# A change to a kernel

A Trainium2 kernel in Tile. Each change is traced through the code before it is run; then its result is given, and at the end why.

## The inputs

From the reference program:

~~~python
D_MODEL = 1024
BATCH = 1
SEQ = 1024
DEPTH = 1
N_HEADS = 8
N_KV_GROUPS = 2
GROUP_SIZE = N_HEADS // N_KV_GROUPS
HEAD_DIM = 64
NSA_WIDTH = N_HEADS * HEAD_DIM
KV_WIDTH = N_KV_GROUPS * HEAD_DIM
CMP_STRIDE = 16
CMP_BLOCK = 2 * CMP_STRIDE
CMP_HIDDEN = 256
SEL_BLOCK = 64
SEL_PER_CMP = SEL_BLOCK // CMP_STRIDE
N_SELECT = 16
WINDOW = 512
Q_BLOCK = 128
LRU_WIDTH = 512
LRU_BLOCKS = 8
LRU_BLOCK_DIM = LRU_WIDTH // LRU_BLOCKS
CONV_WIDTH = 4
LRU_C = 8.0
N_BUCKETS = 32
MAX_DISTANCE = 128
N_BRANCHES = 2
EPS = 1e-6
NEG = -1e30
FORCE_SCORE = 1e9
IN_SIZES = (NSA_WIDTH, 6 * KV_WIDTH, NSA_WIDTH, 3 * N_HEADS, LRU_WIDTH, LRU_WIDTH, N_BRANCHES * D_MODEL)
D_IN = NSA_WIDTH + 6 * KV_WIDTH + NSA_WIDTH + 3 * N_HEADS + LRU_WIDTH + LRU_WIDTH + N_BRANCHES * D_MODEL
kernel_name = "hybrid_nsa_rglru_gated_block"
_drawn_inputs = setup_inputs
def setup_inputs(seed: int = 0) -> dict:
    key = jax.random.key(seed)
    ks = jax.random.split(key, 24)
    nrm = lambda k, shape, s: jax.random.normal(k, shape, jnp.float32) * s
    u = jax.random.uniform(ks[17], (LRU_WIDTH,), jnp.float32, 0.9, 0.999)
    sig = u ** (1.0 / LRU_C)
    lru_lambda = jnp.log(sig) - jnp.log1p(-sig)
    return {
        "x": nrm(ks[0], (BATCH, SEQ, D_MODEL), 1.0),
        "norm_gain": 1.0 + nrm(ks[1], (D_MODEL,), 0.1),
        "w_in": nrm(ks[2], (D_MODEL, D_IN), D_MODEL ** -0.5),
        "q_norm_gain": 1.0 + nrm(ks[3], (HEAD_DIM,), 0.1),
        "k_norm_gain": 1.0 + nrm(ks[4], (3, HEAD_DIM), 0.1),
        "cmp_pe": nrm(ks[5], (2, CMP_BLOCK, HEAD_DIM), 0.5),
        "cmp_w1": nrm(ks[6], (2, CMP_BLOCK * HEAD_DIM, CMP_HIDDEN), (CMP_BLOCK * HEAD_DIM) ** -0.5),
        "cmp_b1": nrm(ks[7], (2, CMP_HIDDEN), 0.02),
        "cmp_w2": nrm(ks[8], (2, CMP_HIDDEN, HEAD_DIM), CMP_HIDDEN ** -0.5),
        "rel_bias": nrm(ks[9], (N_BUCKETS, N_HEADS), 0.5),
        "conv_w": nrm(ks[10], (CONV_WIDTH, LRU_WIDTH), CONV_WIDTH ** -0.5),
        "conv_b": nrm(ks[11], (LRU_WIDTH,), 0.02),
        "lru_wa": nrm(ks[12], (LRU_BLOCKS, LRU_BLOCK_DIM, LRU_BLOCK_DIM), LRU_BLOCK_DIM ** -0.5),
        "lru_ba": nrm(ks[13], (LRU_WIDTH,), 0.02),
        "lru_wx": nrm(ks[14], (LRU_BLOCKS, LRU_BLOCK_DIM, LRU_BLOCK_DIM), LRU_BLOCK_DIM ** -0.5),
        "lru_bx": nrm(ks[15], (LRU_WIDTH,), 0.02),
        "lru_lambda": lru_lambda,
        "w_proj_a": nrm(ks[18], (NSA_WIDTH, D_MODEL), NSA_WIDTH ** -0.5),
        "w_proj_b": nrm(ks[19], (LRU_WIDTH, D_MODEL), LRU_WIDTH ** -0.5),
        "w_out": nrm(ks[20], (D_MODEL, D_MODEL), D_MODEL ** -0.5),
    }
def setup_inputs(seed=0):
    import zlib
    import numpy as np
    out = dict(_drawn_inputs(seed))
    spreads = {}
    factors = {'q_norm_gain': 8.0,
     'k_norm_gain': 8.0,
     'cmp_b1': 8.0,
     'rel_bias': 3.438,
     'lru_ba': 64.0,
     'lru_bx': 43.839}
    for name, (base, spread) in spreads.items():
        noise = np.random.default_rng([zlib.crc32(name.encode()), seed]).standard_normal(out[name].shape)
        drawn = base * np.exp(spread * noise) if base else spread * noise
        out[name] = __import__('jax').numpy.asarray(drawn.astype(out[name].dtype))
    for name, factor in factors.items():
        out[name] = (out[name] * factor).astype(out[name].dtype)
    return out
~~~

## The kernel

This version passes the check below. Parts that the changes do not touch are left out, as marked.

~~~python
from contextlib import ExitStack
import numpy as np
import concourse.bass as bass
import concourse.tile as tile
from concourse import mybir
from concourse.masks import make_identity
FT = mybir.dt.float32
FR = mybir.dt.float32r
AF = mybir.ActivationFunctionType
OP = mybir.AluOpType
AX = mybir.AxisListType
PSUM = bass.MemoryType.PSUM
DRAM = bass.MemoryType.DRAM
S = 1024
DM = 1024
NT = S // 128
NH = 8
HD = 64
EPS = 1e-6
NEG = -1e30
NF = 383
NB = 71
NROW = NF + 16 * NB
NTILE = 12
NEV = 5
F_MIN = 0.9
LAT = 12.0
F_PREP = 1.3
F_JOB = 1.3
F_LEAD = 4.0
def f(ap):
    return ap.bitcast(FT)
def fr(ap):
    return ap.bitcast(FR)
def build(tc, A, out, dbg=None):
    with ExitStack() as ctx:
        _build(ctx, tc, A, out, dbg)
def _build(ctx, tc, A, out, dbg):
    nc = tc.nc
    dbg = dbg or {}
    V, C, G, T = nc.vector, nc.scalar, nc.gpsimd, nc.tensor
    dma = nc.sync.dma_start
    def pool(name, bufs=1, space=None):
        st = ctx.enter_context(ExitStack())
        kw = {"space": space} if space else {}
        return st, st.enter_context(tc.tile_pool(name=name, bufs=bufs, **kw))
    _, K = pool("const")
    _, ST = pool("stream")
    _, PS = pool("psum", 1, PSUM)
    _, DR = pool("dram", 1, DRAM)
    def ps_s():
        return PS.tile([128, 1024], FT, name="ps_s", bufs=2)
    def ps_t():
        return PS.tile([128, 512], FT, name="ps_t", bufs=2)
    def ps_o():
        return PS.tile([128, 512], FT, name="ps_o", bufs=1)
    def ps_f():
        return PS.tile([128, 512], FT, name="ps_f", bufs=1)
    def ta(dt=FT):
        return K.tile([128, S], dt, name="t", bufs=NTILE)
    def te():
        return K.tile([128, 512], FT, name="ev", bufs=NEV)
    def mm3(o, lh, ll, rh, rl, first, last):
        T.matmul(o, lh, rh, start=first, stop=False)
        T.matmul(o, lh, rl, start=False, stop=False)
        T.matmul(o, ll, rh, start=False, stop=last)
    def wload(raw_ap):
        raw = ST.tile([128, 1024], FT, name="w_raw", bufs=2)
        dma(raw, raw_ap)
        return raw
    def wsplit(raw, k, into=None):
        if into is None:
            into = [ST.tile([128, 1024], FR, name=n, bufs=2) for n in ("w_hi", "w_lo")]
        hi, lo = into
        C.activation(hi, raw, AF.Copy)
        G.tensor_tensor(out=lo, in0=raw, in1=f(hi), op=OP.subtract)
        return [x.rearrange("p (k n) -> p k n", k=k) for x in (hi, lo)]
    def wtile(raw_ap, k, into=None):
        return wsplit(wload(raw_ap), k, into)
    def rsq(o, ss, n, p, w):
        G.tensor_scalar(out=o, in0=ss, scalar1=1.0 / n, scalar2=EPS, op0=OP.mult, op1=OP.add)
        G.tensor_tensor(out=o, in0=o, in1=nhalf[0:p, 0:w], op=OP.pow)
    ident = K.tile([128, 128], FT, name="ident")
    make_identity(nc, ident)
    gain = K.tile([128, 8], FT, name="gain")
    dma(gain, A["gain"])
    hT_h = K.tile([128, 8, S], FR, name="big_h")
    hT_l = K.tile([128, 8, S], FR, name="big_l")
    nhalf = K.tile([128, 8], FT, name="nhalf")
    V.memset(nhalf, -0.5)
    ssq = K.tile([128, 8], FT, name="ssq")
    rstd = K.tile([128, 8], FT, name="rstd")
    for half in range(2):
        xs = []
        for b in range(4):
            tb = half * 4 + b
            xt = ta()
            (dma if b % 2 else nc.scalar.dma_start)(xt, A["x"][tb * 128:(tb + 1) * 128, :])
            sq = ta()
            C.activation(sq, xt, AF.Square, accum_out=ssq[:, tb:tb + 1])
            rsq(rstd[:, tb:tb + 1], ssq[:, tb:tb + 1], DM, 128, 1)
            V.tensor_scalar(out=xt, in0=xt, scalar1=rstd[:, tb:tb + 1], scalar2=None, op0=OP.mult)
            xs.append(xt)
        for kc in range(8):
# ... lines 105 to 111 left out
    ident_r = K.tile([128, 128], FR, name="ident_r")
    V.tensor_copy(ident_r, ident)
    kcT = K.tile([128, 2, 2, 64], FR, name="kcT")
    vcc = K.tile([64, 2, 2, 64], FR, name="vcc")
    kgain = K.tile([128, 3, 64], FT, name="kgain")
    gq = K.tile([128, 64], FT, name="gq")
    dma(kgain, A["kgain"].rearrange("(o a) d -> o a d", o=1).to_broadcast([128, 3, 64]))
    dma(gq, A["qgain"].rearrange("(o d) -> o d", o=1).to_broadcast([128, 64]))
    gains = K.tile([128, 6, 64], FT, name="gains")
    V.tensor_scalar(out=gains[:, 0:4], in0=gq[:, None, :].to_broadcast([128, 4, 64]), scalar1=HD ** -0.5,
                    scalar2=None, op0=OP.mult)
    V.tensor_copy(gains[:, 4:6], kgain[:, 1:3])
    w4 = K.tile([128, 128], FT, name="w4")
    dma(w4, A["w4"])
    bias = K.tile([128, NH, 256], FT, name="bias")
    cbias = K.tile([128, NH, 64], FT, name="cbias")
    bg = K.tile([128, NT, 24], FT, name="bg")
    def chunk_half(o, wh, wl, half):
        t = slice(half * 512, (half + 1) * 512)
        for kc in range(8):
            mm3(o, wh[:, kc], wl[:, kc], hT_h[:, kc, t], hT_l[:, kc, t], kc == 0, kc == 7)
    def chunk(c):
        wh, wl = wtile(A["w_in"][c], 8)
        s = ps_s()
        for half in range(2):
            chunk_half(s[:, half * 512:(half + 1) * 512], wh, wl, half)
        return s
    rows_t = DR.tile([NH, NROW], FT, name="rows")
    rows = rows_t[:, :]
    rel = K.tile([32, NH], FT, name="rel")
    dma(rel, A["rel"])
    for c0 in range(0, NROW, 512):
# ... lines 144 to 148 left out
        o = ps_o()
        T.matmul(o[0:NH, :w], rel, hot, start=True, stop=True)
        V.tensor_tensor(out=neg, in0=o[0:NH, :w], in1=neg, op=OP.add)
        dma(rows_t[:, c0:c0 + w], neg)
    for q in range(2):
        raw = ta().rearrange("p (h j) -> p h j", h=4)
        dma(raw, bass.AP(tensor=rows.tensor, offset=rows.offset + 4 * q * NROW, ap=[[1, 128], [NROW, 4], [1, 256]]))
        V.tensor_copy(bias[:, q * 4:(q + 1) * 4], raw[:, :, ::-1])
    raw = ta()[:, 0:512].rearrange("p (h j) -> p h j", h=8)
    for h in range(NH):
        dma(raw[:, h], bass.AP(tensor=rows.tensor, offset=rows.offset + h * NROW + NF,
                               ap=[[1, 8], [NB, 16], [1, 64]]))
    V.tensor_copy(cbias, raw[:, :, ::-1])
    lp = K.tile([128, 8, 4], FT, name="lp")
    dma(lp, A["lru_p"])
    conv_w, conv_b, ba, bx, lam = lp[:, 0:4, :], lp[:, 4, :], lp[:, 5, :], lp[:, 6, :], lp[:, 7, :]
    vw = lambda t: t.rearrange("p (w n e) -> p w n e", w=2, n=4)
    gw_raw, gw_h, gw_l = vw(ta()), vw(ta(FR)), vw(ta(FR))
    G.memset(gw_raw, 0.0)
    for b in range(2):
        r = slice(b * 64, (b + 1) * 64)
        dma(gw_raw[r, :, :, r], A["lru_w"][r])
    C.activation(gw_h, gw_raw, AF.Copy)
    V.tensor_tensor(out=gw_l, in0=gw_raw, in1=f(gw_h), op=OP.subtract)
    cw2 = K.tile([128, 2, 2, 64], FT, name="cw2")
    dma(cw2, A["cw2"])
    cb1 = K.tile([128, 2, 2], FT, name="cb1")
    dma(cb1, A["cb1"])
    pe = K.tile([128, 2, 16], FT, name="pe")
    dma(pe, A["pe"])
    y = K.tile([128, 8, 4], FT, name="spt")
    V.tensor_scalar(out=y[:, 0], in0=lam, scalar1=-1.0, scalar2=None, op0=OP.mult)
    V.tensor_tensor(out=y[:, 1], in0=lam, in1=y[:, 0], op=OP.min)
    C.activation(y[:, 2], y[:, 1], AF.Exp)
    V.tensor_scalar(out=y[:, 3], in0=y[:, 2], scalar1=2.0, scalar2=None, op0=OP.add)
    V.reciprocal(y[:, 3], y[:, 3])
    V.tensor_tensor(out=y[:, 3], in0=y[:, 3], in1=y[:, 2], op=OP.mult)
    V.tensor_tensor(out=y[:, 4], in0=y[:, 3], in1=y[:, 3], op=OP.mult)
    V.memset(y[:, 5], 1.0 / 19)
    for n in (17, 15, 13, 11, 9, 7, 5, 3, 1):
        V.tensor_tensor(out=y[:, 5], in0=y[:, 5], in1=y[:, 4], op=OP.mult)
        V.tensor_scalar(out=y[:, 5], in0=y[:, 5], scalar1=1.0 / n, scalar2=None, op0=OP.add)
    V.tensor_tensor(out=y[:, 5], in0=y[:, 5], in1=y[:, 3], op=OP.mult)
    V.tensor_scalar(out=y[:, 6], in0=y[:, 0], scalar1=0.0, scalar2=0.5, op0=OP.max, op1=OP.mult)
    V.tensor_tensor(out=y[:, 5], in0=y[:, 5], in1=y[:, 6], op=OP.add)
    m8sp = K.tile([128, 4], FT, name="m8sp")
    V.tensor_scalar(out=m8sp, in0=y[:, 5], scalar1=-16.0, scalar2=None, op0=OP.mult)
    yb = DR.tile([4, 128, S], FT, name="yb")
    def lru(n):
        s = chunk(2 * n)
        u = ta()
        C.activation(u, s, AF.Copy)
        uc = ta()
        V.tensor_scalar(out=uc, in0=u, scalar1=conv_w[:, 3, n:n + 1],
                        scalar2=conv_b[:, n:n + 1], op0=OP.mult, op1=OP.add)
        for k in range(3):
            V.scalar_tensor_tensor(out=uc[:, 3 - k:], in0=u[:, 0:S - 3 + k], scalar=conv_w[:, k, n:n + 1],
                                   in1=uc[:, 3 - k:], op0=OP.mult, op1=OP.add)
        uh, ul = ta(FR), ta(FR)
        C.activation(uh, uc, AF.Copy)
        V.tensor_tensor(out=ul, in0=uc, in1=f(uh), op=OP.subtract)
        s = chunk(2 * n + 1)
        sg = ta()
        C.activation(sg, s, AF.Sigmoid)
        V.tensor_tensor(out=sg, in0=sg, in1=s, op=OP.mult)
        yield
        gates = []
        for w, b_ in ((0, ba), (1, bx)):
            g_ = ta()
            for half in range(2):
                s = ps_t()
                t = slice(half * 512, (half + 1) * 512)
                mm3(s, gw_h[:, w, n], gw_l[:, w, n], uh[:, t], ul[:, t], True, True)
                C.activation(g_[:, t], s, AF.Sigmoid, bias=b_[:, n:n + 1])
            gates.append(g_)
        r, i = gates
        sc = m8sp[:, n:n + 1]
        th, a = ta(), ta()
        C.activation(th, r, AF.Tanh, scale=sc)
        C.activation(a, r, AF.Exp, scale=sc)
        G.tensor_tensor(out=r, in0=a, in1=a, op=OP.mult)
        V.scalar_tensor_tensor(out=r, in0=r, scalar=1.0, in1=th, op0=OP.add, op1=OP.mult)
        G.tensor_tensor(out=i, in0=i, in1=uc, op=OP.mult)
        C.activation(r, r, AF.Sqrt, scale=-1.0)
        V.tensor_tensor(out=i, in0=i, in1=r, op=OP.mult)
        V.tensor_tensor_scan(out=th, data0=a, data1=i, initial=0.0, op0=OP.mult, op1=OP.add)
        V.tensor_tensor(out=th, in0=th, in1=sg, op=OP.mult)
        dma(yb[n], th)
        yield
    def compress():
        kv = []
        for j in range(2):
            s = chunk(8 + j)
            kv.append(ta())
            C.activation(kv[j], s, AF.Copy)
        yield
        for j in range(2):
            flat = [ta().rearrange("p (l g c) -> p l g c", l=8, g=2) for _ in range(2)]
            for b in range(2):
                G.memset(flat[b][:, :, :, 63:64], 0.0)
            for g in range(2):
                d = ta()
                dma(d[0:64], kv[j][g * 64:(g + 1) * 64])
                dma(d[64:128, 0:S - 1], kv[j][g * 64:(g + 1) * 64, 1:S])
                for b in range(2):
                    dv = d.rearrange("p (c l s) -> p c l s", l=8, s=2)
                    V.tensor_tensor(out=flat[b][:, :, g, 0:63].rearrange("p l c -> p c l"),
                                    in0=dv[:, b:b + 63, :, 0],
                                    in1=pe[:, j, None, b * 8:(b + 1) * 8].to_broadcast([128, 63, 8]), op=OP.add)
            s = ps_s()
            for q in range(4):
                w1 = ta().rearrange("p (l n) -> p l n", l=4)
                dma(w1, A["cw1"][:, j, q * 4:(q + 1) * 4])
                for l in range(4):
                    fl = flat[q // 2][:, (q % 2) * 4 + l]
                    for hf in range(2):
                        T.matmul(s[:, hf * 512:hf * 512 + 128], w1[:, l, hf * 128:(hf + 1) * 128], fl,
                                 start=(q == 0 and l == 0), stop=(q == 3 and l == 3))
            hs = ta()
            hid, sg = [hs[:, o:o + 256].rearrange("p (h c) -> p h c", h=2) for o in (0, 256)]
            for hf in range(2):
                z = s[:, hf * 512:hf * 512 + 128]
                C.activation(sg[:, hf], z, AF.Sigmoid, bias=cb1[:, j, hf:hf + 1])
# ... lines 272 to 297 left out
            else:
                C.activation(vcc[:, :, 0], ov, AF.Copy)
                V.tensor_tensor(out=vcc[:, :, 1], in0=ov, in1=f(vcc[:, :, 0]), op=OP.subtract)
            yield
    g0, g1, g2, g3, cm = lru(0), lru(1), lru(2), lru(3), compress()
    for g in (g0, g1, g0, g2, g1, g3, g2, cm, g3, cm, cm):
        next(g)
    qT = [ta(FR) for _ in range(4)]
    kT = [[ta(FR) for _ in range(2)] for _ in range(2)]
    vv = [ta(FR).rearrange("p (t a d) -> p t a d", t=8, a=2) for _ in range(2)]
    qkv1 = DR.tile([NT, 128, 512], FT, name="qkv1")
    def branch_gates():
        v = lambda t: t[:, 0:192].rearrange("p (k b) -> p k b", k=8)
        wr, wh, wl = v(ta()), v(ta(FR)), v(ta(FR))
        dma(wr, A["w_br"])
        C.activation(wh, wr, AF.Copy)
        V.tensor_tensor(out=wl, in0=wr, in1=f(wh), op=OP.subtract)
        raw = ta()
        for half in range(2):
            o = ps_t()
            t = slice(half * 512, (half + 1) * 512)
            for kc in range(8):
                mm3(o[0:24], wh[:, kc], wl[:, kc], hT_h[:, kc, t], hT_l[:, kc, t], kc == 0, kc == 7)
            C.activation(raw[0:24, t], o[0:24], AF.Copy)
        o = ps_t()
        for tb in range(NT):
            T.transpose(o[:, tb * 24:(tb + 1) * 24], raw[0:24, tb * 128:(tb + 1) * 128], ident[0:24, 0:24])
        C.activation(bg, o[:, 0:192].rearrange("p (t b) -> p t b", t=NT), AF.Sigmoid)
    def p_slc():
        return K.tile([128, 4096], FT, name="p_slc", bufs=1)
    def qkv(g):
        big = fr(p_slc())
        ws = [wtile(A["w_tok"][g, k], 2) for k in range(2)]
        ws += [wtile(A["w_tok"][g, k], 2, [big[:, c * 1024:(c + 1) * 1024] for c in (2 * k - 4, 2 * k - 3)])
               for k in range(2, 4)]
        for tb in range(NT - 1, -1, -1):
            o = (ps_f, ps_s)[tb % 2]()[:, 0:512]
            t = slice(tb * 128, (tb + 1) * 128)
            for kc in range(8):
                wh, wl = ws[kc // 2]
                mm3(o, hT_h[:, kc, t], hT_l[:, kc, t], wh[:, kc % 2], wl[:, kc % 2], kc == 0, kc == 7)
            e = te()
            C.activation(e, o, AF.Copy)
            if g:
                dma(qkv1[tb], e)
            else:
                preps.append(prep(0, tb, e))
            for _ in range(6):
                yield
    preps = []
    def prep_stage(n=1):
        for _ in range(n):
            if preps:
                try:
                    next(preps[0])
                except StopIteration:
                    preps.pop(0)
    def prep(g, tb, e=None):
# ... lines 356 to 359 left out
        tk = slice(tb * 128, (tb + 1) * 128)
        ev = e[:, 0:384].rearrange("p (n d) -> p n d", n=6)
        sq = K.tile([128, 6, 64], FT, name="sq", bufs=2)
        C.activation(sq, ev, AF.Square)
        ss = K.tile([128, 6], FT, name="ss", bufs=2)
        V.tensor_reduce(out=ss, in_=sq, op=OP.add, axis=AX.X)
        rsq(ss, ss, HD, 128, 6)
        yield
        V.tensor_tensor(out=sq, in0=ev, in1=ss[:, :, None].to_broadcast([128, 6, 64]), op=OP.mult)
        G.tensor_tensor(out=sq, in0=sq, in1=gains, op=OP.mult)
        yield
        st = K.tile([128, 4, 2, 64], FR, name="st", bufs=2)
        C.activation(st[:, :, 0], sq[:, 0:4], AF.Copy)
        V.tensor_tensor(out=st[:, :, 1], in0=sq[:, 0:4], in1=f(st[:, :, 0]), op=OP.subtract)
        s2 = K.tile([128, 2, 2, 2, 64], FR, name="st", bufs=2)
        y2 = sq[:, 4:6, None, :].to_broadcast([128, 2, 2, 64])
        C.activation(s2[:, :, 0], y2, AF.Copy)
        V.tensor_tensor(out=s2[:, :, 1], in0=y2, in1=f(s2[:, :, 0]), op=OP.subtract)
        ev = e[:, 384:512].rearrange("p (b d) -> p b d", b=2)
        for b in range(2):
# ... lines 380 to 398 left out
    ga = DR.tile([8, 128, S], FT, name="ga")
    gb = DR.tile([8, 128, S], FT, name="gb")
    gn = DR.tile([4, 128, S], FT, name="gn")
    yo = DR.tile([NH, 64, S], FT, name="yo")
    mb = DR.tile([8, 128, S], FT, name="mb")
    def softmax(g, h, i, br, s, n, mx, p):
        hh = g * 4 + h
        parts = 0
# ... lines 407 to 412 left out
        V.tensor_tensor_reduce(out=near, in0=near, in1=bias[:, hh, 256 - nn:], scale=1.0, scalar=-3e38,
                               op0=OP.add, op1=OP.max, accum_out=acc())
# ... lines 415 to 421 left out
        V.tensor_reduce(out=mx[:, 3:4], in_=mx[:, 0:parts], op=OP.max, axis=AX.X, negate=True)
        C.activation(p, s, AF.Exp, bias=mx[:, 3:4], accum_out=mx[:, 4:5])
        V.reciprocal(mx[:, 5:6], mx[:, 4:5])
        G.tensor_scalar(out=p, in0=p, scalar1=mx[:, 5:6],
                        scalar2=bg[:, i, 8 * (br + 1) + hh:8 * (br + 1) + hh + 1], op0=OP.mult, op1=OP.mult)
    def scores(g, i, br):
        b0 = max(0, i - 4) if br else 0
        n = (i + 1 - b0) * 128
        p = K.tile([128, 2560], FT, name="p_win", bufs=1) if br else p_slc()
        p = p[:, 0:4 * n].rearrange("p (h k) -> p h k", h=4)
        def job(h):
            s = ps_s()
            if n <= 512:
                off, cuts = 0, [0, n]
            else:
                a = n // 2
                off, cuts = 512 - a, [0, a, n]
            for c0, c1 in zip(cuts, cuts[1:]):
                for hl in range(2):
                    T.matmul(s[:, off + c0:off + c1], qT[h][:, i * 128:(i + 1) * 128],
                             kT[br][hl][:, b0 * 128 + c0:b0 * 128 + c1], start=(hl == 0), stop=(hl == 1))
            mx = K.tile([128, 8], FT, name="mx", bufs=6)
            softmax(g, h, i, br, s[:, off:off + n], n, mx, p[:, h])
        return [p[:, h] for h in range(4)], [lambda h=h: job(h) for h in range(4)]
    def cmp_scores(g, i):
# ... lines 447 to 451 left out
        p = K.tile([128, 4, 64], FT, name="pc", bufs=2)
        mx = K.tile([128, 4, 4], FT, name="mxc", bufs=2)
        V.tensor_tensor(out=p[:, :, :n], in0=s, in1=cbias[:, 4 * g:4 * g + 4, 64 - n:], op=OP.add)
        V.tensor_reduce(out=mx[:, 0], in_=p[:, :, :n], op=OP.max, axis=AX.X, negate=True)
        V.tensor_scalar(out=mx[:, 0], in0=mx[:, 0], scalar1=1e29, scalar2=None, op0=OP.min)
        for h in range(4):
            C.activation(p[:, h, :n], p[:, h, :n], AF.Exp, bias=mx[:, 0, h:h + 1], accum_out=mx[:, 1, h:h + 1])
        V.tensor_scalar(out=mx[:, 1], in0=mx[:, 1], scalar1=1e-30, scalar2=None, op0=OP.max)
        V.reciprocal(mx[:, 2], mx[:, 1])
        V.tensor_tensor(out=mx[:, 2], in0=mx[:, 2], in1=bg[:, i, 4 * g:4 * g + 4], op=OP.mult)
        G.tensor_tensor(out=p[:, :, :n], in0=p[:, :, :n], in1=mx[:, 2, :, None].to_broadcast([128, 4, n]), op=OP.mult)
        return [p[:, h] for h in range(4)]
    def tr(p, c0, n):
# ... lines 465 to 467 left out
        ph = K.tile([128, 512], FR, name="ph", bufs=2)
        pl = K.tile([128, 512], FR, name="pl", bufs=2)
        C.activation(ph[0:n], pt[0:n], AF.Copy)
        V.tensor_tensor(out=pl[0:n], in0=pt[0:n], in1=f(ph[0:n]), op=OP.subtract)
# ... lines 472 to 474 left out
        T.matmul(o, vf, pp[0], start=first, stop=False)
        T.matmul(o, vf, pp[1], start=False, stop=last)
    def finish(g, i, o):
        e = te()[0:64]
        C.activation(e, o[0:64], AF.Copy)
        V.tensor_tensor(out=e, in0=o[64:128], in1=e, op=OP.add)
        dma(yo[4 * g:4 * g + 4, :, i * 128:(i + 1) * 128].rearrange("h d t -> d h t"),
            e.rearrange("d (h t) -> d h t", h=4))
        if g == 0:
            preps.append(prep(1, i))
    def units(g):
        for i in range(NT - 1, -1, -1):
            st = {}
            def acc(i=i, st=st):
                if "o" not in st:
                    st["o"] = ps_o()
                return st["o"]
            def step(p, kb, b0, br, i=i, acc=acc):
                pp = tr(p, (kb - b0) * 128, 128)
                return lambda: pv(acc(), pp, vv[br][:, kb], br == 0 and kb == 0, False)
            def last(i=i, st=st, acc=acc):
                n = 8 * (i + 1)
                pp = tr(st["pc"], 0, n)
                def go():
                    pv(acc(), pp, vcc[0:n, g], False, True)
                    finish(g, i, st["o"])
                return go
            for br in (0, 1):
                b0 = max(0, i - 4) if br else 0
                def jobs(i=i, br=br, st=st):
                    st[br], js = scores(g, i, br)
                    if br:
                        js = [lambda: st.__setitem__("pc", cmp_scores(g, i))] + js
                    return js
                steps = [lambda kb=kb, b0=b0, br=br, st=st, step=step: step(st[br], kb, b0, br)
                         for kb in range(b0, i + 1)]
                if br:
                    steps.append(last)
                yield jobs, steps
    def side_work():
        seq = [("b", m) for m in range(8)] + [("n", m) for m in range(4)] + [("a", m) for m in range(8)]
        src = [(A["w_in"][{"b": 10, "n": 18, "a": 22}[k] + m], 8) for k, m in seq]
        src += [(A["w_pb"][t], 4) for t in range(4)]
        raw = [wload(src[0][0]), wload(src[1][0])]
        ws = [wsplit(raw.pop(0), 8)]
        def weights(c):
            if c + 1 < len(src):
                ws.append(wsplit(raw.pop(0), src[c + 1][1]))
            if c + 2 < len(src):
                raw.append(wload(src[c + 2][0]))
            return ws.pop(0)
        yield 0
        for c, (kind, m) in enumerate(seq):
            wh, wl = weights(c)
            for half in range(2):
                o = ps_f()
                t = slice(half * 512, (half + 1) * 512)
                for kc in range(8):
                    mm3(o, wh[:, kc], wl[:, kc], hT_h[:, kc, t], hT_l[:, kc, t], kc == 0, kc == 7)
                    if kc < 7:
                        yield 0.645
                e = te()
                C.activation(e, o, AF.Tanh, scale=0.5)
                if kind == "n":
                    V.scalar_tensor_tensor(out=e, in0=e, scalar=1.0, in1=o, op0=OP.add, op1=OP.mult)
                dma({"a": ga, "b": gb, "n": gn}[kind][m, :, t], e)
                yield 0.645
        yb2 = K.tile([128, 4, 2, S], FR, name="big_l")
        for kc in range(4):
            yt = ta()
            dma(yt, yb[kc])
            C.activation(yb2[:, kc, 0], yt, AF.Copy)
            V.tensor_tensor(out=yb2[:, kc, 1], in0=yt, in1=f(yb2[:, kc, 0]), op=OP.subtract)
        for m in range(8):
            if m % 2 == 0:
                wh, wl = weights(20 + m // 2)
            c = slice((m % 2) * 128, (m % 2 + 1) * 128)
            for half in range(2):
                tk = slice(half * 512, (half + 1) * 512)
                g_ = te()
                dma(g_, gb[m, :, tk])
                s = ps_f()
                for kc in range(4):
                    mm3(s, wh[:, kc, c], wl[:, kc, c], yb2[:, kc, 0, tk], yb2[:, kc, 1, tk], kc == 0, kc == 3)
                    if kc < 3:
                        yield 0.645
                V.scalar_tensor_tensor(out=g_, in0=g_, scalar=1.0, in1=s, op0=OP.add, op1=OP.mult)
                dma(mb[m, :, tk], g_)
                yield 0.645
    side = side_work()
    owed = [0.0]
    def fill(us):
        owed[0] += us
        while owed[0] > 0:
            d = next(side, None)
            if d is None:
                owed[0] = 0.0
                return
            owed[0] -= d
    def attention():
        late = []
        def drain():
            if late:
                late.pop(0)()
# ... lines 579 to 606 left out
        drain()
        for _ in side:
            pass
    branch_gates()
    if True:
        for _ in qkv(0):
            prep_stage()
        for _ in qkv(1):
            prep_stage()
        attention()
    if True:
        m1 = K.tile([128, 8, S], FR, name="big_h")
        big = fr(p_slc())
        pa = [wtile(A["w_pa"][t], 4, None if t < 2 else
                    [big[:, c * 1024:(c + 1) * 1024] for c in (2 * t - 4, 2 * t - 3)]) for t in range(4)]
        mT = {}
        for half in (1, 0):
            tk = slice(half * 512, (half + 1) * 512)
            ya = []
            for kc in range(4):
                yt, gt = te(), te()
                dma(yt, yo[2 * kc:2 * kc + 2, :, tk].rearrange("h d t -> (h d) t"))
                dma(gt, gn[kc, :, tk])
                V.scalar_tensor_tensor(out=yt, in0=yt, scalar=0.5, in1=gt, op0=OP.mult, op1=OP.mult)
                y2 = ta(FR)
                C.activation(y2[:, 0:512], yt, AF.Copy)
                V.tensor_tensor(out=y2[:, 512:], in0=yt, in1=f(y2[:, 0:512]), op=OP.subtract)
                ya.append(y2)
            for m in range(8):
                gt, bt = te(), te()
                dma(gt, ga[m, :, tk])
                dma(bt, mb[m, :, tk])
                s = ps_f()
                wh, wl = pa[m // 2]
                c = slice((m % 2) * 128, (m % 2 + 1) * 128)
                for kc in range(4):
                    mm3(s, wh[:, kc, c], wl[:, kc, c], ya[kc][:, 0:512], ya[kc][:, 512:], kc == 0, kc == 3)
                V.scalar_tensor_tensor(out=gt, in0=gt, scalar=1.0, in1=s, op0=OP.add, op1=OP.mult)
                G.tensor_tensor(out=gt, in0=gt, in1=bt, op=OP.add)
                mt = m1[:, m] if half else ta(FR)
                C.activation(mt[:, 0:512], gt, AF.Copy, scale=0.5)
                V.scalar_tensor_tensor(out=mt[:, 512:], in0=gt, scalar=0.5, in1=f(mt[:, 0:512]),
                                       op0=OP.mult, op1=OP.subtract)
                mT[half, m] = mt
        wo2 = K.tile([128, 8, S], FR, name="big_l")
        for nh in range(2):
            c = slice(nh * 512, (nh + 1) * 512)
            if nh == 0:
                wo = [wo2[:, kc] for kc in range(8)]
            else:
                wp = fr(p_slc())
                wo = [wp[:, kc * 1024:(kc + 1) * 1024] for kc in range(4)]
                wo += [ST.tile([128, 1024], FR, name=("w_hi", "w_lo")[kc % 2], bufs=2) for kc in range(4)]
            for kp in range(4):
                raw = ST.tile([128, 1024], FT, name="w_raw", bufs=2)
                dma(raw, A["w_out"][nh, kp])
                for k in range(2):
                    r = raw[:, k * 512:(k + 1) * 512]
                    C.activation(wo[2 * kp + k][:, 0:512], r, AF.Copy)
                    G.tensor_tensor(out=wo[2 * kp + k][:, 512:], in0=r, in1=f(wo[2 * kp + k][:, 0:512]), op=OP.subtract)
            for tb in (4, 5, 6, 7, 0, 1, 2, 3):
                t = slice(tb * 128, (tb + 1) * 128)
                xt = te()
                dma(xt, A["x"][t, c])
                s = ps_t()
                for kc in range(8):
                    mt = mT[tb // 4, kc]
                    th = slice((tb % 4) * 128, (tb % 4 + 1) * 128)
                    tl = slice(512 + (tb % 4) * 128, 512 + (tb % 4 + 1) * 128)
                    mm3(s, mt[:, th], mt[:, tl], wo[kc][:, 0:512], wo[kc][:, 512:], kc == 0, kc == 7)
                V.tensor_tensor(out=xt, in0=s, in1=xt, op=OP.add)
                dma(out[t, c], xt)
    if "yo" in dbg:
        dma(dbg["yo"], yo)
def _bucket_table():
# ... lines 682 to 694 left out
def layout(I):
# ... lines 696 to 705 left out
    L = {"x": c(I["x"][0])}
# ... lines 707 to 720 left out
    L["cw1"] = c(I["cmp_w1"].reshape(2, 16, 128, 256).transpose(2, 0, 1, 3))
    L["cw2"] = c(I["cmp_w2"].reshape(2, 2, 128, 64).transpose(2, 0, 1, 3))
    L["cb1"] = c(I["cmp_b1"].reshape(2, 2, 128).transpose(2, 0, 1))
    L["pe"] = c(I["cmp_pe"].reshape(2, 16, 2, 64).transpose(2, 3, 0, 1).reshape(128, 2, 16))
    L["kgain"], L["qgain"] = c(I["k_norm_gain"]), c(I["q_norm_gain"])
    proj = lambda a: c(a.reshape(4, 128, 4, 256).transpose(2, 1, 0, 3).reshape(4, 128, 1024))
    L["w_pa"], L["w_pb"] = proj(I["w_proj_a"]), proj(I["w_proj_b"])
    L["w_out"] = c(I["w_out"].reshape(4, 2, 128, 2, 512).transpose(3, 0, 2, 1, 4).reshape(2, 4, 128, 1024))
    L["hot"], L["neg"] = _bucket_table()
    L["w4"] = np.where(np.arange(128)[None, :] <= np.arange(128)[:, None], np.float32(NEG), np.float32(0)).astype(np.float32)
    L["rel"] = c(I["rel_bias"])
    return L
def kernel(**inputs):
    import concourse.bacc as _bacc
    from concourse.bass_utils import run_bass_kernel_spmd as _run
    L = layout({k: np.asarray(v) for k, v in inputs.items()})
    nc = _bacc.Bacc("TRN2", target_bir_lowering=False, num_devices=1)
    arrays, args = {}, {}
    for name, a in L.items():
        arrays[f"in_{name}"] = a
        args[name] = nc.dram_tensor(f"in_{name}", a.shape, mybir.dt.from_np(a.dtype), kind="ExternalInput").ap()
    out = nc.dram_tensor("out_0", (S, DM), FT, kind="ExternalOutput").ap()
    with tile.TileContext(nc) as tc:
        build(tc, args, out)
    r = _run(nc, [arrays], core_ids=[0])
    return r.results[0]["out_0"].reshape(1, S, DM)
~~~

## The check

Each version is built for the chip and then run in the instruction-level simulator with its race detector on. The run must end, and the outputs must be finite and agree with the reference within bounds. A version can fail by a data race, a semaphore race, a deadlock, NaN or inf, wrong values, a read of memory that it has not written, or a refusal by the build. The simulator fills memory that was never written with NaN and refuses most reads of bytes that still belong to an earlier tile. Tile gives a tile its slot at its first write; tiles of one tag take their slots in the order in which the code first writes them, while other ready work may be reordered; a deadlock over slots is found when the kernel is built.

## Change 1, to the kernel above

~~~diff
--- before.py
+++ after.py
@@ -20,6 +20,8 @@
 NEG = -1e30
 NF = 383
 NB = 71
+SMALL = (("gain", 8), ("kgain", 192), ("qgain", 64), ("w4", 128), ("lru_p", 32), ("cw2", 256), ("cb1", 4), ("pe", 32))
+NSMALL = sum(w for _, w in SMALL)
 NROW = NF + 16 * NB
 NTILE = 12
 NEV = 5
@@ -82,8 +84,13 @@
         G.tensor_tensor(out=o, in0=o, in1=nhalf[0:p, 0:w], op=OP.pow)
     ident = K.tile([128, 128], FT, name="ident")
     make_identity(nc, ident)
-    gain = K.tile([128, 8], FT, name="gain")
-    dma(gain, A["gain"])
+    small = K.tile([128, NSMALL], FT, name="small")
+    part = {}
+    c0 = 0
+    for n_, w in SMALL:
+        part[n_] = small[:, c0:c0 + w]
+        c0 += w
+    gain = part["gain"]
     hT_h = K.tile([128, 8, S], FR, name="big_h")
     hT_l = K.tile([128, 8, S], FR, name="big_l")
     nhalf = K.tile([128, 8], FT, name="nhalf")
@@ -95,7 +102,9 @@
         for b in range(4):
             tb = half * 4 + b
             xt = ta()
-            (dma if b % 2 else nc.scalar.dma_start)(xt, A["x"][tb * 128:(tb + 1) * 128, :])
+            dma(xt, A["x"][tb * 128:(tb + 1) * 128, :])
+            if tb == 1:
+                dma(small, A["small"])
             sq = ta()
             C.activation(sq, xt, AF.Square, accum_out=ssq[:, tb:tb + 1])
             rsq(rstd[:, tb:tb + 1], ssq[:, tb:tb + 1], DM, 128, 1)
@@ -113,16 +122,13 @@
     V.tensor_copy(ident_r, ident)
     kcT = K.tile([128, 2, 2, 64], FR, name="kcT")
     vcc = K.tile([64, 2, 2, 64], FR, name="vcc")
-    kgain = K.tile([128, 3, 64], FT, name="kgain")
-    gq = K.tile([128, 64], FT, name="gq")
-    dma(kgain, A["kgain"].rearrange("(o a) d -> o a d", o=1).to_broadcast([128, 3, 64]))
-    dma(gq, A["qgain"].rearrange("(o d) -> o d", o=1).to_broadcast([128, 64]))
+    kgain = part["kgain"].rearrange("p (b d) -> p b d", b=3)
+    gq = part["qgain"]
     gains = K.tile([128, 6, 64], FT, name="gains")
     V.tensor_scalar(out=gains[:, 0:4], in0=gq[:, None, :].to_broadcast([128, 4, 64]), scalar1=HD ** -0.5,
                     scalar2=None, op0=OP.mult)
     V.tensor_copy(gains[:, 4:6], kgain[:, 1:3])
-    w4 = K.tile([128, 128], FT, name="w4")
-    dma(w4, A["w4"])
+    w4 = part["w4"]
     bias = K.tile([128, NH, 256], FT, name="bias")
     cbias = K.tile([128, NH, 64], FT, name="cbias")
     bg = K.tile([128, NT, 24], FT, name="bg")
@@ -159,8 +165,7 @@
         dma(raw[:, h], bass.AP(tensor=rows.tensor, offset=rows.offset + h * NROW + NF,
                                ap=[[1, 8], [NB, 16], [1, 64]]))
     V.tensor_copy(cbias, raw[:, :, ::-1])
-    lp = K.tile([128, 8, 4], FT, name="lp")
-    dma(lp, A["lru_p"])
+    lp = part["lru_p"].rearrange("p (a n) -> p a n", n=4)
     conv_w, conv_b, ba, bx, lam = lp[:, 0:4, :], lp[:, 4, :], lp[:, 5, :], lp[:, 6, :], lp[:, 7, :]
     vw = lambda t: t.rearrange("p (w n e) -> p w n e", w=2, n=4)
     gw_raw, gw_h, gw_l = vw(ta()), vw(ta(FR)), vw(ta(FR))
@@ -170,12 +175,9 @@
         dma(gw_raw[r, :, :, r], A["lru_w"][r])
     C.activation(gw_h, gw_raw, AF.Copy)
     V.tensor_tensor(out=gw_l, in0=gw_raw, in1=f(gw_h), op=OP.subtract)
-    cw2 = K.tile([128, 2, 2, 64], FT, name="cw2")
-    dma(cw2, A["cw2"])
-    cb1 = K.tile([128, 2, 2], FT, name="cb1")
-    dma(cb1, A["cb1"])
-    pe = K.tile([128, 2, 16], FT, name="pe")
-    dma(pe, A["pe"])
+    cw2 = part["cw2"].rearrange("p (j h d) -> p j h d", j=2, h=2)
+    cb1 = part["cb1"].rearrange("p (j h) -> p j h", j=2)
+    pe = part["pe"].rearrange("p (j l) -> p j l", j=2)
     y = K.tile([128, 8, 4], FT, name="spt")
     V.tensor_scalar(out=y[:, 0], in0=lam, scalar1=-1.0, scalar2=None, op0=OP.mult)
     V.tensor_tensor(out=y[:, 1], in0=lam, in1=y[:, 0], op=OP.min)
@@ -300,7 +302,7 @@
                 V.tensor_tensor(out=vcc[:, :, 1], in0=ov, in1=f(vcc[:, :, 0]), op=OP.subtract)
             yield
     g0, g1, g2, g3, cm = lru(0), lru(1), lru(2), lru(3), compress()
-    for g in (g0, g1, g0, g2, g1, g3, g2, cm, g3, cm, cm):
+    for g in (g0, cm, g1, g0, cm, g2, g1, cm, g3, g2, g3):
         next(g)
     qT = [ta(FR) for _ in range(4)]
     kT = [[ta(FR) for _ in range(2)] for _ in range(2)]
@@ -325,6 +327,8 @@
         C.activation(bg, o[:, 0:192].rearrange("p (t b) -> p t b", t=NT), AF.Sigmoid)
     def p_slc():
         return K.tile([128, 4096], FT, name="p_slc", bufs=1)
+    def p_win():
+        return K.tile([128, 2560], FT, name="p_win", bufs=1)
     def qkv(g):
         big = fr(p_slc())
         ws = [wtile(A["w_tok"][g, k], 2) for k in range(2)]
@@ -427,7 +431,7 @@
     def scores(g, i, br):
         b0 = max(0, i - 4) if br else 0
         n = (i + 1 - b0) * 128
-        p = K.tile([128, 2560], FT, name="p_win", bufs=1) if br else p_slc()
+        p = p_win() if br else p_slc()
         p = p[:, 0:4 * n].rearrange("p (h k) -> p h k", h=4)
         def job(h):
             s = ps_s()
@@ -480,6 +484,7 @@
         V.tensor_tensor(out=e, in0=o[64:128], in1=e, op=OP.add)
         dma(yo[4 * g:4 * g + 4, :, i * 128:(i + 1) * 128].rearrange("h d t -> d h t"),
             e.rearrange("d (h t) -> d h t", h=4))
+        finished.add((g, i))
         if g == 0:
             preps.append(prep(1, i))
     def units(g):
@@ -511,6 +516,38 @@
                 if br:
                     steps.append(last)
                 yield jobs, steps
+    mT = {}
+    def merge(half, pa, m1, y1, ps):
+        tk = slice(half * 512, (half + 1) * 512)
+        ya = []
+        for kc in range(4):
+            yt, gt = te(), te()
+            dma(yt, yo[2 * kc:2 * kc + 2, :, tk].rearrange("h d t -> (h d) t"))
+            dma(gt, gn[kc, :, tk])
+            V.scalar_tensor_tensor(out=yt, in0=yt, scalar=0.5, in1=gt, op0=OP.mult, op1=OP.mult)
+            y2 = y1[:, kc] if y1 is not None else ta(FR)
+            C.activation(y2[:, 0:512], yt, AF.Copy)
+            V.tensor_tensor(out=y2[:, 512:], in0=yt, in1=f(y2[:, 0:512]), op=OP.subtract)
+            ya.append(y2)
+        for m in range(8):
+            gt, bt = te(), te()
+            dma(gt, ga[m, :, tk])
+            dma(bt, mb[m, :, tk])
+            s = ps[m % len(ps)]()[:, 0:512]
+            wh, wl = pa[m // 2]
+            c = slice((m % 2) * 128, (m % 2 + 1) * 128)
+            for kc in range(4):
+                mm3(s, wh[:, kc, c], wl[:, kc, c], ya[kc][:, 0:512], ya[kc][:, 512:], kc == 0, kc == 3)
+                if kc < 3:
+                    yield 0.645
+            V.scalar_tensor_tensor(out=gt, in0=gt, scalar=1.0, in1=s, op0=OP.add, op1=OP.mult)
+            G.tensor_tensor(out=gt, in0=gt, in1=bt, op=OP.add)
+            mt = m1[:, m] if m1 is not None else ta(FR)
+            C.activation(mt[:, 0:512], gt, AF.Copy, scale=0.5)
+            V.scalar_tensor_tensor(out=mt[:, 512:], in0=gt, scalar=0.5, in1=f(mt[:, 0:512]),
+                                   op0=OP.mult, op1=OP.subtract)
+            mT[half, m] = mt
+            yield 0.645
     def side_work():
         seq = [("b", m) for m in range(8)] + [("n", m) for m in range(4)] + [("a", m) for m in range(8)]
         src = [(A["w_in"][{"b": 10, "n": 18, "a": 22}[k] + m], 8) for k, m in seq]
@@ -523,7 +560,6 @@
             if c + 2 < len(src):
                 raw.append(wload(src[c + 2][0]))
             return ws.pop(0)
-        yield 0
         for c, (kind, m) in enumerate(seq):
             wh, wl = weights(c)
             for half in range(2):
@@ -561,13 +597,22 @@
                 V.scalar_tensor_tensor(out=g_, in0=g_, scalar=1.0, in1=s, op0=OP.add, op1=OP.mult)
                 dma(mb[m, :, tk], g_)
                 yield 0.645
+        d2 = K.tile([128, 8, S], FR, name="big_l")
+        for t in range(4):
+            into = None if t < 2 else [d2[:, 2 * t], d2[:, 2 * t + 1]]
+            pa.append(wtile(A["w_pa"][t], 4, into))
+        while (1, 4) not in finished:
+            yield 0.0
+        yield from merge(1, pa, K.tile([128, 8, S], FR, name="big_h"), d2, (ps_f,))
+    pa = []
+    finished = set()
     side = side_work()
     owed = [0.0]
     def fill(us):
         owed[0] += us
         while owed[0] > 0:
             d = next(side, None)
-            if d is None:
+            if not d:
                 owed[0] = 0.0
                 return
             owed[0] -= d
@@ -607,6 +652,8 @@
         drain()
         for _ in side:
             pass
+        for _ in merge(0, pa, None, None, (ps_f, ps_s)):
+            pass
     branch_gates()
     if True:
         for _ in qkv(0):
@@ -615,55 +662,23 @@
             prep_stage()
         attention()
     if True:
-        m1 = K.tile([128, 8, S], FR, name="big_h")
-        big = fr(p_slc())
-        pa = [wtile(A["w_pa"][t], 4, None if t < 2 else
-                    [big[:, c * 1024:(c + 1) * 1024] for c in (2 * t - 4, 2 * t - 3)]) for t in range(4)]
-        mT = {}
-        for half in (1, 0):
-            tk = slice(half * 512, (half + 1) * 512)
-            ya = []
-            for kc in range(4):
-                yt, gt = te(), te()
-                dma(yt, yo[2 * kc:2 * kc + 2, :, tk].rearrange("h d t -> (h d) t"))
-                dma(gt, gn[kc, :, tk])
-                V.scalar_tensor_tensor(out=yt, in0=yt, scalar=0.5, in1=gt, op0=OP.mult, op1=OP.mult)
-                y2 = ta(FR)
-                C.activation(y2[:, 0:512], yt, AF.Copy)
-                V.tensor_tensor(out=y2[:, 512:], in0=yt, in1=f(y2[:, 0:512]), op=OP.subtract)
-                ya.append(y2)
-            for m in range(8):
-                gt, bt = te(), te()
-                dma(gt, ga[m, :, tk])
-                dma(bt, mb[m, :, tk])
-                s = ps_f()
-                wh, wl = pa[m // 2]
-                c = slice((m % 2) * 128, (m % 2 + 1) * 128)
-                for kc in range(4):
-                    mm3(s, wh[:, kc, c], wl[:, kc, c], ya[kc][:, 0:512], ya[kc][:, 512:], kc == 0, kc == 3)
-                V.scalar_tensor_tensor(out=gt, in0=gt, scalar=1.0, in1=s, op0=OP.add, op1=OP.mult)
-                G.tensor_tensor(out=gt, in0=gt, in1=bt, op=OP.add)
-                mt = m1[:, m] if half else ta(FR)
-                C.activation(mt[:, 0:512], gt, AF.Copy, scale=0.5)
-                V.scalar_tensor_tensor(out=mt[:, 512:], in0=gt, scalar=0.5, in1=f(mt[:, 0:512]),
-                                       op0=OP.mult, op1=OP.subtract)
-                mT[half, m] = mt
-        wo2 = K.tile([128, 8, S], FR, name="big_l")
         for nh in range(2):
             c = slice(nh * 512, (nh + 1) * 512)
             if nh == 0:
-                wo = [wo2[:, kc] for kc in range(8)]
+                ws, ww = fr(p_slc()), fr(p_win())
+                wo = [(w[:, k * 1024:k * 1024 + 512], w[:, k * 1024 + 512:(k + 1) * 1024])
+                      for w, n_ in ((ws, 4), (ww, 2)) for k in range(n_)]
+                wo += [[K.tile([128, 512], FR, name=n_, bufs=2) for n_ in ("ph", "pl")] for _ in range(2)]
             else:
-                wp = fr(p_slc())
-                wo = [wp[:, kc * 1024:(kc + 1) * 1024] for kc in range(4)]
-                wo += [ST.tile([128, 1024], FR, name=("w_hi", "w_lo")[kc % 2], bufs=2) for kc in range(4)]
+                w = K.tile([128, 8, S], FR, name="big_l")
+                wo = [(w[:, k, 0:512], w[:, k, 512:]) for k in range(8)]
             for kp in range(4):
-                raw = ST.tile([128, 1024], FT, name="w_raw", bufs=2)
-                dma(raw, A["w_out"][nh, kp])
+                raw = wload(A["w_out"][nh, kp])
                 for k in range(2):
                     r = raw[:, k * 512:(k + 1) * 512]
-                    C.activation(wo[2 * kp + k][:, 0:512], r, AF.Copy)
-                    G.tensor_tensor(out=wo[2 * kp + k][:, 512:], in0=r, in1=f(wo[2 * kp + k][:, 0:512]), op=OP.subtract)
+                    wh, wl = wo[2 * kp + k]
+                    C.activation(wh, r, AF.Copy)
+                    G.tensor_tensor(out=wl, in0=r, in1=f(wh), op=OP.subtract)
             for tb in (4, 5, 6, 7, 0, 1, 2, 3):
                 t = slice(tb * 128, (tb + 1) * 128)
                 xt = te()
@@ -673,7 +688,7 @@
                     mt = mT[tb // 4, kc]
                     th = slice((tb % 4) * 128, (tb % 4 + 1) * 128)
                     tl = slice(512 + (tb % 4) * 128, 512 + (tb % 4 + 1) * 128)
-                    mm3(s, mt[:, th], mt[:, tl], wo[kc][:, 0:512], wo[kc][:, 512:], kc == 0, kc == 7)
+                    mm3(s, mt[:, th], mt[:, tl], wo[kc][0], wo[kc][1], kc == 0, kc == 7)
                 V.tensor_tensor(out=xt, in0=s, in1=xt, op=OP.add)
                 dma(out[t, c], xt)
     if "yo" in dbg:
@@ -722,13 +737,15 @@
     L["cw2"] = c(I["cmp_w2"].reshape(2, 2, 128, 64).transpose(2, 0, 1, 3))
     L["cb1"] = c(I["cmp_b1"].reshape(2, 2, 128).transpose(2, 0, 1))
     L["pe"] = c(I["cmp_pe"].reshape(2, 16, 2, 64).transpose(2, 3, 0, 1).reshape(128, 2, 16))
-    L["kgain"], L["qgain"] = c(I["k_norm_gain"]), c(I["q_norm_gain"])
     proj = lambda a: c(a.reshape(4, 128, 4, 256).transpose(2, 1, 0, 3).reshape(4, 128, 1024))
     L["w_pa"], L["w_pb"] = proj(I["w_proj_a"]), proj(I["w_proj_b"])
     L["w_out"] = c(I["w_out"].reshape(4, 2, 128, 2, 512).transpose(3, 0, 2, 1, 4).reshape(2, 4, 128, 1024))
     L["hot"], L["neg"] = _bucket_table()
     L["w4"] = np.where(np.arange(128)[None, :] <= np.arange(128)[:, None], np.float32(NEG), np.float32(0)).astype(np.float32)
     L["rel"] = c(I["rel_bias"])
+    bc = lambda a: np.broadcast_to(a.reshape(1, -1), (128, a.size))
+    L["kgain"], L["qgain"] = bc(I["k_norm_gain"]), bc(I["q_norm_gain"])
+    L["small"] = c(np.concatenate([L.pop(n).reshape(128, w) for n, w in SMALL], axis=1))
     return L
 def kernel(**inputs):
     import concourse.bacc as _bacc
~~~

### Trace

1. The hunks in order.
 - `SMALL`/`NSMALL`: eight widths, used by one tile.
 - `small = K.tile([128, NSMALL])` replaces eight tiles; `part[...]` are slices of it.
 - x loads all go on the sync queue, and `dma(small, A["small"])` is issued at `tb == 1`.
 - `kgain`, `gq`, `w4`, `lp`, `cw2`, `cb1`, `pe` become views of `small`.
 - Generator order changes to `(g0, cm, g1, g0, cm, g2, g1, cm, g3, g2, g3)`; it touches tag "t" (12 slots) and ps_s/ps_t.
 - `p_win()` helper, same tag.
 - `finished.add((g, i))`.
 - `merge` generator: tags ev, t, ps_f/ps_s, yo/gn/ga/mb.
 - `side_work`: `yield 0` removed; a tail adds `d2` on tag big_l, `pa`, a waiting loop and merge(1) with a new big_h tile.
 - `fill` stops on a falsy value.
 - `attention` ends with merge(0).
 - The final part uses p_slc, p_win, ph/pl for `nh == 0` and big_l for `nh == 1`.
 - `layout`: `kgain`/`qgain` broadcast, `small` concatenated.

2. Widths of `small`: 8+192+64+128+32+256+4+32 = 716 floats. The old tiles held 8, 3·64, 64, 128, 8·4, 2·2·64, 2·2 and 2·16, also 716. Space does not grow. Each reshape matches: kgain 192 = 3·64, lp 32 = 8·4, cw2 256 = 2·2·64, cb1 4 = 2·2, pe 32 = 2·16. In `layout`, `bc` gives (128, 192) and (128, 64), and `reshape(128, w)` keeps the partition first. The layouts of `gain` and `lru_p` are in left-out lines, but the old DMAs loaded them into 128-partition tiles of the same sizes. `L.pop` removes the separate inputs, and no printed line still reads them from `A`. Closed.

3. Who writes `small` before its first read? `dma(small, A["small"])` at half 0, b = 1 is the only write and covers the whole tile. The users of `gain` are in the kc loop after b = 3, and all other views are read later still. Tile orders the DMA before those reads. Closed.

4. The generator order. Is there room in tag "t", `bufs=NTILE` = 12? A tile leaves its slot after its last accessor, and first writes happen in code order, so tiles still needed later must be counted at each first write.
 - Before the loop: `gw_raw, gw_h, gw_l = vw(ta()), vw(ta(FR)), vw(ta(FR))`. `gw_raw` is finished after the split; `gw_h` and `gw_l` are read by `mm3(s, gw_h[:, w, n], ...)` in every lru's second part. Held: 2. The xs and bias `raw` tiles are finished.
 - `next(g0)`: u, uc, uh, ul, sg. `u` is last read in the conv loop. `uc` (for `in1=uc`), `uh`, `ul` (gate matmuls) and `sg` (`in1=sg`) survive the yield. Held: 6.
 - `next(cm)`: `kv.append(ta())` twice, then `yield`. Both are read only after the yield, by `dma(d[0:64], kv[j]...)`. Held: 8.
 - `next(g1)`: u is 9, uc 10, uh 11, ul 12, and sg takes u's slot. Held afterwards: uc, uh, ul, sg more, so 12.
 - `next(g0)`: the first act is `g_ = ta()`, written by `C.activation(g_[:, t], s, AF.Sigmoid, ...)`. That needs a thirteenth slot.

5. Can any of the twelve become free before that write?
 - `gw_h`, `gw_l`: needed by this gate's successors and by lru 1 to 3.
 - lru 0's `uh`, `ul`: needed also for w = 1, whose matmuls write fresh `ps_t()` tiles. ps_t has 2 slots; the two halves of w = 0 fill them, and those are released only by the activations that write `g_`. So the w = 1 matmuls cannot run ahead of `g_`.
 - lru 0's `uc`: last read in `G.tensor_tensor(out=i, in0=i, in1=uc)`, where `i` is the gate tile after `g_`.
 - lru 0's `sg`: last read in the product with `th`, a still later tile of the tag.
 - `kv[0]`, `kv[1]`: read into `d`, a later tile of the tag.
 - lru 1's uc, uh, ul, sg: last used in `next(g1)`'s second part, whose outputs are later tiles of the tag.
 Every release depends on an instruction that comes after the first write of `g_` and depends on a later tile of the same tag. Reordering ready work does not help, since first writes of one tag keep code order. This is a cycle.

6. Is the count consistent with the old order `(g0, g1, g0, g2, g1, g3, g2, cm, ...)`? Before g0's second part: 2 + 4 + 4 = 10. Then `r` is 11 and `i` is 12; after that uh and ul are released, and th and a use their slots. It fits exactly. g2's first part then starts from 2 + 4 = 6, the same pattern. `cm` came when only g3's tiles were held beside gw: 2 + 4 + 2 = 8, then the compress or g3 tiles fit. Moving `cm` up adds the 2 kv tiles to a peak that was already at the limit. The constant `NTILE = 12` appears as unchanged context. The finding stands.

7. Remaining places, briefly. big_l: yb2's last readers precede `d2`, whose pa parts 4 to 7 and y1 parts 0 to 3 do not overlap; the `nh == 1` tile follows merge(0). big_h: hT_h's printed readers are finished by the time merge(1) writes m1.

8. `while (1, 4) not in finished: yield 0.0` stops `fill` by `if not d`. The drain `for _ in side: pass` would spin only if (1, 4) were missing. `finish` adds it when that unit's `go` runs, i = 4 lies well before the end in `range(NT - 1, -1, -1)`, and `drain()` precedes the loop. The body of `attention` is partly left out, so nothing more is claimed. The yo reads of half 1 come after the writes of i = 4 to 7 in trace order.

9. merge(0): 4 `ya` plus 8 `mt` is 12 tiles of tag "t", with qT, kT and vv finished; it fits. Final part: p_slc gives 4 pairs, p_win 2 (2048 of 2560 columns), ph/pl 2, eight in all, each half 512 wide. The operands are legal for ACT, GpSimd and TensorE, all in SBUF. Closed.

10. Forecast. The certain fault, on every schedule, is the thirteenth live tile of tag "t" at the first gate of lru 0: two gw, four of lru 0, two kv and four of lru 1 all wait on work behind it. Slot deadlocks are found when the kernel is built, so this is met before any value is computed. The other hunks showed no fault.

Verdict before the run: it deadlocks (chance of passing: 4 in 100).

### Result

The version deadlocked.

~~~text
DeadlockException: Deadlock detected!
Tile ps_t_712 (needed by I-713, InstMatmult from kernel.py::66) is waiting for a slot of tag 'ps_t' (without tag= or offset=, a tile's tag is its name) of pool 'psum' (bufs=2); all of that tag's slots are held by ps_t_701, ps_t_706.
Tile t_700 (needed by I-705, InstActivation from kernel.py::224) is waiting for a slot of tag 't' (without tag= or offset=, a tile's tag is its name) of pool 'const' (bufs=12); all of that tag's slots are held by t_298, t_299, t_395, t_400, t_401, t_459, t_517, t_574, t_633, t_638, t_639, t_697.
Tile w_hi_1041 (needed by I-1043, InstActivation from kernel.py::77) is waiting for a slot of tag 'w_hi' (without tag= or offset=, a tile's tag is its name) of pool 'stream' (bufs=2); all of that tag's slots are held by w_hi_816, w_hi_882.
Tile w_raw_1317 (needed by I-1318, InstDMACopy from kernel.py::71) is waiting for a slot of tag 'w_raw' (without tag= or offset=, a tile's tag is its name) of pool 'stream' (bufs=2); all of that tag's slots are held by w_raw_1039, w_raw_1105.
If the tiles on a line above must be live at the same time, raise bufs= for their tag or give some of them another tag.
  line 760, in kernel: with tile.TileContext(nc) as tc:
~~~

## Trying a fix

Steps 4 and 5 found it. t_700, kernel.py::224, is lru 0's first gate; the twelve holders are t_298, t_299 (gw), t_395 to t_459 (lru 0), t_517, t_574 (kv), t_633 to t_697 (lru 1). ps_t_712 waits behind it. The generator order must lower that peak; no buffer need grow.

~~~diff
--- before.py
+++ after.py
@@ -303,5 +303,5 @@
             yield
     g0, g1, g2, g3, cm = lru(0), lru(1), lru(2), lru(3), compress()
-    for g in (g0, cm, g1, g0, cm, g2, g1, cm, g3, g2, g3):
+    for g in (g0, cm, g0, cm, cm, g1, g2, g1, g3, g2, g3):
         next(g)
     qT = [ta(FR) for _ in range(4)]
~~~

Compression still starts early, between the parts of lru 0: 2 + 4 + 2 = 8 held, and the gates raise that to 10. Both later compress parts start with only gw and kv. The lru pairs then peak at 2 + 8 + 2 = 12, the old limit. Every generator keeps its number of steps and no space is added. The risk left is the untested tail: merge, big_l and the left-out attention lines. Chance of passing: 88 in 100.

The patched version passed the check.

The pass confirms that the patched order fits twelve slots and that the rest of change 1, including the forecast's "untested tail", holds in this check; no run tested those hunks alone, and the patched version was not run on a chip. The patch cures the fault for the check. It gives up the interleaving of compress with lru 1 and 2; only its first part still falls between lru 0's halves. No other printed place needs mending.

## Why change 1 failed

Tiles of one tag get their slots at their first writes, in code order, and a slot is freed only by its tile's last use. When all holders wait for work behind the next first write, no reordering helps. The check's description gives the order rule; the build enforces it. Before the change, no two lrus were half done while `compress` held its `kv` tiles, so no generator's next part needed a thirteenth slot.

On a chip. The build stops while the instructions are being ordered, so no program exists and nothing reaches a chip.

The trace in hindsight. The forecast was right: steps 4 and 5 decided it by counting the slots and closing the cycle.

One phrase of step 5 is false: lru 1's tiles "last used in `next(g1)`'s second part, whose outputs are later tiles of the tag". Its `uh` and `ul` feed `mm3(s, ...)`, whose output is `ps_t()`; they stay held because those PSUM slots are stuck behind `g_`.

Step 3 on the users of `gain`, and steps 7 and 8 on the readers and on `attention`, rested partly on left-out lines. The failing build stopped before they could be tested. The patched version keeps those hunks and passed, which agrees with them as a whole but tests none alone.

To carry over. When generators that share one slot tag are reordered, count at every `next` the tiles still held across each yield, including those kept for the whole sequence, and compare the total at each later first write, that tile included, with the tag's `bufs`. A total above `bufs` is a deadlock only when no holder's last use can run before that write.
